# Block mixing differential attention and bidirectional mLSTM branches over 1024 tokens

A Trainium2 kernel in Tile, and a series of changes to it. Each change is traced through the code, then its result is given.

The kernel normalises `x`, splits it into high and low fp32r parts, and projects it with weights that pass through small slot groups in `wpool` (`raw=2`, `wH=3`, `wL=3`, `gt=1`). Eight attention heads run first, then four mLSTM heads in chunks of 256 tokens. Gated branch outputs and gate values go to the DRAM tiles `self.ya`, `self.yb` and `self.tg`, and the mixing passes read them back. After a short set-up, the work is first collected as `Unit` objects by `Weaver`, which merges lists by estimated time and keeps the order inside each list and lane. PE runs its instructions in that emitted order under `tc.manual_schedule`, while Tile adds the waits, gives out the slots and schedules the other engines.

## The inputs

The reference program's inputs, by name, type and shape:

~~~text
x: float32 [1, 1024, 1024]
positions: int32 [1, 1024]
norm_g: float32 [1, 1024]
w_in: float32 [1, 1024, 11280]
ml_gate_b: float32 [1, 4, 4]
ml_conv_w: float32 [1, 5, 2048]
ml_norm_g: float32 [1, 4, 256]
da_lambda: float32 [1, 4, 64]
da_subln_g: float32 [1, 128]
gate_b: float32 [1, 2, 1024]
w_branch_a: float32 [1, 1024, 1024]
w_branch_b: float32 [1, 1024, 1024]
w_out: float32 [1, 1024, 1024]
final_g: float32 [1024]
~~~

## The kernel

This version passes the check below. Parts that the changes do not touch are left out, as marked.

~~~python
import numpy as np
import concourse.bass as bass
import concourse.tile as tile
from concourse import mybir
from concourse.masks import make_identity
F32 = mybir.dt.float32
F32R = mybir.dt.float32r
I32 = mybir.dt.int32
AF = mybir.ActivationFunctionType
ALU = mybir.AluOpType
AX = mybir.AxisListType
S = 1024
D = 1024
EPS = 1e-6
NH_A, DH = 4, 256
NH_B = 8
L = 256
NC = S // L
NB = L // 128
LAMBDA_INIT = 0.8 - 0.6 * float(np.exp(-0.0))
OFF = dict(aq=0, ak=1024, av=2048, ao=3072, az=4096, ag=5120, bq=5136, bk=6160, bv=7184, bz=8208, ga=9232, gb=10256)
PI = float(np.pi)
def two_pi_parts():
    full = 2.0 * np.pi
    p1 = np.floor(full * 2.0 ** 9) / 2.0 ** 9
    p2 = np.floor((full - p1) * 2.0 ** 21) / 2.0 ** 21
    p3 = float(np.float32(full - p1 - p2))
    return float(p1), float(p2), p3
INF = 1.0e9
FILL = (2, 0, 0, 0, 0, 0, 0, 3, 2, 0, 1, 0, 1, 0)
MM = 0.214
TP = 0.109
LAG = dict(Th=2.5, Sh=1.7, PVh=4.9, Mh=8.3, Fh=4.5, qk=5.3, T=6.8, PV=3.9, M=0.3, F=1.4, TTh=2.0, TT=1.8, POh=1.0,
           PO=1.5, Wh=2.4, W=22.0, STh=2.1, ST=4.9, th=1.7, t=4.5, aq=1.4, outh=8.1, out=30.4, G=3.9)
class Unit:
    __slots__ = ("cost", "fn", "keys", "tag", "hold", "name", "after", "lane")
    def __init__(self, cost, fn, keys=(), tag=None, hold=0.0, name=None, after=(), lane=0):
        self.cost, self.fn, self.keys = cost, fn, keys
        self.tag, self.hold, self.name, self.after, self.lane = tag, hold, name, after, lane
def wide(t):
    return t.rearrange("p k e -> p (k e)").rearrange("p (k e) -> p k e", e=256)
class Weaver:
    def __init__(self):
        self.now, self.free, self.ends, self.banks, self.out, self.coming = 0.0, {}, {}, {}, [], set()
    def ready(self, u):
        t = 0.0
        for n, d in u.after:
            t = max(t, self.ends.get(n, INF if n in self.coming else 0.0) + d)
        if u.tag:
            held = sorted(self.free.get(u.tag, []))
            n = self.banks.get(u.tag, 1)
            if len(held) >= n:
                t = max(t, held[-n])
        return t
    def put(self, u):
        self.now = max(self.now, self.ready(u)) + u.cost
        if u.tag:
            self.free[u.tag] = (self.free.get(u.tag, []) + [self.now + u.hold])[-8:]
        if u.name:
            self.ends[u.name] = self.now
        self.out.append(u)
    def add(self, *units):
        for u in units:
            self.put(u)
    def weave(self, *lists):
        lanes = {}
        for i, un in enumerate(lists):
            total, c = sum(u.cost for u in un) or 1.0, 0.0
            for u in un:
                lanes.setdefault((i, u.lane), []).append((c / total, u))
                c += u.cost
        self.coming = {u.name for un in lists for u in un if u.name}
        heads = list(lanes.values())
        while heads:
            best = min(heads, key=lambda l: (max(self.ready(l[0][1]), self.now), l[0][0]))
            u = best.pop(0)[1]
            self.put(u)
            self.coming.discard(u.name)
            heads = [l for l in heads if l]
class Block:
    def __init__(self, tc, A):
        self.tc, self.nc, self.A = tc, tc.nc, A
        nc = self.nc
        self.v, self.a, self.p, self.t, self.q = nc.vector, nc.scalar, nc.gpsimd, nc.tensor, nc.sync
        self.wt = {}
        self.raws = {}
        for n in ("w1", "w2", "wy", "wr"):
            setattr(self, n, _Late(self, "_" + n))
        self.gc = {}
    def mm(self, out, pairs):
        n = len(pairs)
        for i, (l, r) in enumerate(pairs):
            self.t.matmul(out, lhsT=l, rhs=r, start=(i == 0), stop=(i == n - 1))
    def tr(self, out, in_):
        k = in_.shape[0]
        self.t.transpose(out, in_, self.ident[0:k, 0:k])
    def rsqrt(self, pool, ssq, scale, bias, name, bufs=1):
        shp = list(ssq.shape)
        t = lambda n: pool.tile(shp, F32, name=f"{name}_{n}", tag=f"rsq{n}{shp[1]}", bufs=bufs)
# ... lines 100 to 110 left out
    def col_src(self, key):
        kind = key[0]
        if kind == "w_in":
            return self.A["w_in"][0][:, key[1]:key[1] + 128]
        return self.A[kind][0][:, key[1]:key[1] + 128]
    def load_raw(self, key):
        if key in self.raws:
            return self.raws[key]
        raw = self.wpool.tile([128, 8, 128], F32, name="raw", tag="raw")
        if key[0] == "ag":
            src = self.A["w_in"][0][:, OFF["ag"]:OFF["ag"] + 16]
            self.q.dma_start(out=raw[:, :, 0:16], in_=src.rearrange("(k p) e -> p k e", p=128))
        elif key[0] in ("av", "bv"):
# ... lines 124 to 130 left out
    def load_w(self, key):
        if key in self.wt:
            return
        wH = self.wpool.tile([128, 8, 128], F32R, name="wH", tag="wH")
        wL = self.wpool.tile([128, 8, 128], F32R, name="wL", tag="wL")
# ... lines 136 to 178 left out
    PIECES = 8
    def proj(self, key, half, done, H=None, name=None):
        box = {}
        step = 24 // self.PIECES
        def piece(i):
            if i == 0:
                box["ps"] = self.psA.tile([128, 512], F32, name="pj", tag="pj", bufs=2)
# ... lines 186 to 197 left out
    def v_units(self, seg, n, done, after=()):
        box = {}
        def piece(s2, g):
            if g == 0:
                box["ps"] = self.psA.tile([128, 2, 256], F32, name="pj", tag="pj", bufs=2)
# ... lines 203 to 216 left out
    def bank(self, tag, shape=(128, 512)):
        return self.psB.tile(list(shape), F32, name=tag, tag=tag, bufs=self.banks[tag])
    def load_small(self, pool):
        A, q, cp = self.A, self.a, self.const
        self.posi = pool.tile([8, 128], I32, name="posi")
        q.dma_start(out=self.posi, in_=A["positions"].rearrange("o (t c) -> (o t) c", c=128))
        self.inv = pool.tile([128, 32], F32, name="inv")
        q.dma_start(out=self.inv, in_=A["inv_freq"].broadcast_to([128, 32]))
        self.gin = pool.tile([8, 128], F32, name="gin")
        q.dma_start(out=self.gin, in_=A["norm_g"].rearrange("o (t c) -> (o t) c", c=128))
    def load_rest(self, pool):
        A, q, cp = self.A, self.q, self.const
        self.rows = rows = pool.tile([105, 128], F32, name="rows")
# ... lines 230 to 233 left out
        self.lp = pool.tile([128, 4, 64], F32, name="lp")
        q.dma_start(out=self.lp, in_=A["da_lambda"].rearrange("o g c -> o (g c)").broadcast_to([128, 256])
                    .rearrange("p (g c) -> p g c", g=4))
        self.bias16 = cp.tile([16, 1], F32, name="bias16")
        q.dma_start(out=self.bias16, in_=A["ml_gate_b"].rearrange("o g (n u) -> (o g n) u", u=1))
    def norm_gain(self):
        ps = self.bank("T")
        self.tr(ps[:, 0:8], self.gin)
        self.g_in = self.const.tile([128, 8], F32, name="g_in")
        self.v.tensor_copy(self.g_in, ps[:, 0:8])
    def params(self):
# ... lines 245 to 247 left out
        cols = cp.tile([128, 105], F32, name="cols")
        v.tensor_copy(cols, ps[:, 0:105])
        self.gbh = cp.tile([128, 16], F32, name="gbh")
        v.tensor_scalar(out=self.gbh, in0=cols[:, 0:16], scalar1=0.5, scalar2=None, op0=ALU.mult)
        self.mlg = cp.tile([128, 8], F32, name="mlg")
# ... lines 253 to 255 left out
    def load_x(self, pool, half):
        if half == 0:
            self.xs = []
        for i in range(4 * half, 4 * half + 4):
            t = pool.tile([128, D], F32, name=f"x{i}")
            self.q.dma_start(out=t, in_=self.A["x"][0][i * 128:(i + 1) * 128, :])
            self.xs.append(t)
    def norm_x(self, pool, i):
        x = self.xs[i]
        ssq = pool.tile([128, 1], F32, name="ssqx", bufs=2)
        sq = pool.tile([128, D], F32, name="sq", bufs=2)
        self.a.activation(out=sq, in_=x, func=AF.Square, accum_out=ssq)
        rs = self.rsqrt(pool, ssq, 1.0 / D, EPS, f"rs{i}", bufs=2)
        self.v.tensor_scalar(out=x, in0=x, scalar1=rs[:, 0:1], scalar2=None, op0=ALU.mult)
    def transpose_block(self, i):
        if i == 0:
            pj = [self.psA.tile([128, 512], F32, name="pj", tag="pj", bufs=2) for _ in range(2)]
            self.xps = pj + [self.bank("T") for _ in range(6)]
        for k in range(8):
            self.tr(self.xps[k][:, i * 128:(i + 1) * 128], self.xs[i][:, k * 128:(k + 1) * 128])
    def transpose_x(self, k):
        ps = self.bank("T")
        for i in range(4):
            self.tr(ps[:, i * 128:(i + 1) * 128], self.xs[4 + i][:, k * 128:(k + 1) * 128])
        self.split_h(1, k, ps)
    def split_h(self, half, k, ps):
        g = self.g_in[:, k:k + 1]
        self.a.mul(self.hH[half][:, k, :], ps, g)
        self.v.scalar_tensor_tensor(out=self.hL[half][:, k, :], in0=ps, scalar=g,
                                    in1=self.hH[half][:, k, :].bitcast(F32), op0=ALU.mult, op1=ALU.subtract)
    def lam(self, pool):
        v, a = self.v, self.a
        lp = self.lp
        pr = pool.tile([128, 2, 64], F32, name="pr")
        v.tensor_tensor(out=pr, in0=lp[:, 0::2, :], in1=lp[:, 1::2, :], op=ALU.mult)
        sm = pool.tile([128, 2], F32, name="sm")
        v.tensor_reduce(out=sm, in_=pr, axis=AX.X, op=ALU.add)
        v_e = pool.tile([128, 2], F32, name="v_e")
        a.activation(out=v_e, in_=sm, func=AF.Exp)
        self.nlam = self.const.tile([128, 1], F32, name="nlam")
        v.scalar_tensor_tensor(out=self.nlam, in0=v_e[:, 1:2], scalar=-LAMBDA_INIT, in1=v_e[:, 0:1],
                               op0=ALU.add, op1=ALU.subtract)
    def angles(self, pool):
        v, a = self.v, self.a
        posf = pool.tile([8, 128], F32, name="posf")
# ... lines 301 to 303 left out
        pos = pool.tile([128, 8], F32, name="pos")
        v.tensor_copy(pos, ps[:, 0:8])
        t3 = lambda n: pool.tile([128, 8, 32], F32, name=n)
# ... lines 307 to 327 left out
        scol = pool.tile([128, 1], F32, name="scol")
# ... lines 329 to 332 left out
        for src in (cs, sn):
            rep = pool.tile([128, 8, 4, 32], F32, name="rep", bufs=2)
            v.tensor_copy(rep, src.unsqueeze(2).broadcast_to([128, 8, 4, 32]))
            self.reps.append(rep)
    def tables(self, i, g):
        if g == 0:
            t = self.tab.tile([128, S], F32, name=("cosT", "sinT")[i])
            setattr(self, ("cosT", "sinT")[i], t)
        dst = getattr(self, ("cosT", "sinT")[i])
        ps = self.bank("T")
        for k in range(4):
            self.tr(ps[:, k * 128:(k + 1) * 128], self.reps[i][:, 4 * g + k].rearrange("p a b -> p (a b)"))
        self.v.tensor_scalar(out=dst[:, g * 512:(g + 1) * 512], in0=ps, scalar1=self.scol[:, 0:1], scalar2=None, op0=ALU.mult)
    def ml_gates(self):
        A, v, a, p, q = self.A, self.v, self.a, self.p, self.q
        cp, pool = self.const, self.w2
        X = {}
        def load():
            X["hm"] = hm = pool.tile([128, 8, DH], F32, name="hm", tag="hm", bufs=1)
            X["sm"] = sm = pool.tile([128, S], F32, name="gb0", tag="gb0", bufs=1)
            X["slots"] = [hm[0:64, i, 0:L] for i in range(8)]
            X["used"] = 0
        def small(w):
            X["used"] += w
            return X["sm"][0:64, X["used"] - w:X["used"]]
        def products(half, part):
            if part == 0:
                X["ps"] = self.psA.tile([128, 512], F32, name="pj", tag="pj", bufs=2)
            if half == 0 and part == 0:
                X["gts"] = self.wpool.tile([128, 8, 128], F32, name="gts", tag="raw").rearrange("p k e -> p (k e)")[0:16]
# ... lines 363 to 374 left out
        def rows():
            gd = self.dram.tile([16, S], F32, name="gd")
# ... lines 377 to 407 left out
            gg = self.dram.tile([2, 4 * NC, L], F32, name="gg")
# ... lines 409 to 454 left out
        def columns():
            for nm, src in X["out"].items():
# ... lines 457 to 459 left out
                dst = cp.tile([128, 4 * NC, NB, 2], F32, name="gc_" + nm)
# ... lines 461 to 466 left out
            self.dec = cp.tile([128, 2, 32], F32, name="dec128")
# ... lines 468 to 473 left out
    def gate_units(self, seg, i):
        key = ("w_in", OFF[seg] + 128 * i)
        idx = (0 if seg == "ga" else 8) + i
        def done(half, ps):
            t = self.wpool.tile([128, 512], F32, name="gt", tag="gt")
            self.a.activation(out=t, in_=ps, func=AF.Tanh, scale=0.5, bias=self.gbh[:, idx:idx + 1])
            self.q.dma_start(out=self.tg[seg][i][:, half * 512:(half + 1) * 512], in_=t)
        return sum((self.proj(key, half, lambda ps, half=half: done(half, ps)) for half in range(2)), [])
    def da_proj(self, h, st):
# ... lines 483 to 486 left out
        def first(half, pa):
            c = slice(half * 512, (half + 1) * 512)
            m = [w1.tile([128, 512], F32, name=f"m{i}", tag=f"m{i}", bufs=1) for i in range(2)]
            st["m"] = m
            v.tensor_tensor(out=m[0], in0=pa, in1=self.cosT[:, c], op=ALU.mult)
            v.tensor_tensor(out=m[1], in0=pa, in1=self.sinT[:, c], op=ALU.mult)
        def second(half, pb):
            c = slice(half * 512, (half + 1) * 512)
            if half == 0:
                st["k"] = w1.tile([128, 2, S], F32R, name="kst", tag="kst", bufs=2)
            qH = w1.tile([128, 2, 512], F32R, name="qH", tag="qH", bufs=3)
            qL = w1.tile([128, 2, 512], F32R, name="qL", tag="qL", bufs=3)
            st["q", half] = (qH, qL)
            m = st["m"]
            hl = w1.tile([128, 4, 512], F32R, name="hl", tag="hl", bufs=1)
# ... lines 502 to 508 left out
            dr = self.dram.tile([4, 4, 32, 512], F32, name="stk", tag="stk", bufs=2)
# ... lines 510 to 517 left out
        def zz(half, ps):
            st["g", half] = g = w1.tile([128, 512], F32, name="zg", tag="zg", bufs=2)
            a.activation(out=g, in_=ps, func=AF.Tanh, scale=0.5)
            v.scalar_tensor_tensor(out=g, in0=g, scalar=1.0, in1=ps, op0=ALU.add, op1=ALU.mult)
# ... lines 522 to 529 left out
    def da_v(self, n, sts):
        a, v, w1 = self.a, self.v, self.w1
        def done(s2, ps):
            for i, st in enumerate(sts):
                if s2 == 0:
                    st["v"] = tuple(w1.tile([128, 8, 128], F32R, name=f"v{x}", tag=f"v{x}", bufs=3) for x in "HL")
                vH, vL = (x[:, 2 * s2:2 * s2 + 2, :] for x in st["v"])
                src = ps[:, :, 128 * i:128 * i + 128]
                a.copy(vH, src)
                v.tensor_tensor(out=vL, in0=src, in1=vH.bitcast(F32), op=ALU.subtract)
        return self.v_units("bv", n, done, ((("PV", 2 * n - 2, 3, 1), 0.0),))
    def da_parts(self, h, st):
        v, a, p, q, w1 = self.v, self.a, self.p, self.q, self.w1
        def scores(t, j):
            if t == 0 and j == 0:
                st["Z"] = w1.tile([128, 2, 8], F32, name="Z", tag="Z", bufs=2)
                st["ms"] = w1.tile([128, 8], F32, name="ms", tag="ms", bufs=2)
                st["att"] = w1.tile([128, S], F32, name="att", tag="att", bufs=1)
            qH, qL = st["q", t // 4]
            c = slice((t % 4) * 128, (t % 4) * 128 + 128)
            Z = st["Z"]
# ... lines 551 to 555 left out
            nm = w1.tile([128, 1], F32, name="nm", tag="nm", bufs=3)
            v.tensor_reduce(out=nm, in_=ps, axis=AX.X, op=ALU.max, negate=True)
            e = w1.tile([128, S], F32, name=f"e{j}", tag=f"e{j}", bufs=2 if j == 0 else 1)
            a.activation(out=e, in_=ps, func=AF.Exp, bias=nm[:, 0:1], accum_out=Z[:, j, t:t + 1])
            st["e", j] = e
            if j == 1:
                e0 = st["e", 0]
                r = w1.tile([128, 1], F32, name="r", tag="r", bufs=1)
# ... lines 564 to 567 left out
        def transposes(t, g):
            pt = st["p", t]
            s = slice((t % 2) * 128, (t % 2) * 128 + 128)
            if t % 2 == 0:
                st["pT", t // 2, g] = (w1.tile([128, 4, 256], F32R, name="pH", tag="pH", bufs=2),
                                       w1.tile([128, 4, 256], F32R, name="pL", tag="pL", bufs=2))
            pH, pL = st["pT", t // 2, g]
            ps = self.bank("T", (128, 4, 128))
            for i in range(4):
                self.tr(ps[:, i, :], pt[:, (4 * g + i) * 128:(4 * g + i + 1) * 128])
            a.copy(pH[:, :, s], ps)
            v.tensor_tensor(out=pL[:, :, s], in0=ps, in1=pH[:, :, s].bitcast(F32), op=ALU.subtract)
        def pv(t2, g):
            vH, vL = st["v"]
            if g == 0:
                st["pv"] = self.bank("PV")
            ps = st["pv"]
            pH, pL = st.pop(("pT", t2, g))
            for i in range(4):
                k = 4 * g + i
                for m, (l, r) in enumerate(((vH, pH), (vH, pL), (vL, pH))):
                    self.t.matmul(ps[:, 0:256], lhsT=l[:, k, :], rhs=r[:, i, :], start=(k == 0 and m == 0), stop=(k == 7 and m == 2))
            if g == 1:
                a.copy(st["att"][:, t2 * 256:(t2 + 1) * 256], ps[:, 0:256])
        def squares(t2):
            pt = self.bank("PV")
            for i in range(2):
                t = 2 * t2 + i
                self.tr(pt[:, i * 128:(i + 1) * 128], st["att"][:, t * 128:(t + 1) * 128])
            for i in range(2):
                t = 2 * t2 + i
                x = pt[:, i * 128:(i + 1) * 128]
                a.activation(out=x, in_=x, func=AF.Square, accum_out=st["ms"][:, t:t + 1])
            if t2 == 3:
                zz = w1.tile([128, 8], F32, name="zz", tag="zz", bufs=1)
# ... lines 603 to 610 left out
        def finish():
            rs = st["rs"]
            ps = self.bank("PV")
            self.tr(ps[0:8, 0:128], rs)
            rb = w1.tile([128, 512], F32, name="rb", tag="rb", bufs=1)
            rows = rb[0:8, 0:128]
            a.copy(rows, ps[0:8, 0:128])
            st["rsd"] = dr = self.dram.tile([8, 128], F32, name="rsd", tag="rsd", bufs=2)
            q.dma_start(out=dr, in_=rows)
            st["rb"] = rb
            spread(0)
        def spread(half):
            src = st["rsd"][4 * half:4 * half + 4].rearrange("(o t) c -> o (t c)", o=1).broadcast_to([128, 512])
            q.dma_start(out=st["rb"], in_=src)
        def scale(half):
            g = st["g", half]
            v.scalar_tensor_tensor(out=g, in0=g, scalar=self.subln, in1=st["rb"], op0=ALU.mult, op1=ALU.mult)
            q.dma_start(out=self.yb[h][:, half * 512:(half + 1) * 512], in_=g)
            if half == 0:
                st["rb"] = w1.tile([128, 512], F32, name="rb", tag="rb", bufs=1)
                spread(1)
        return dict(
            S=lambda t, j: Unit(4 * MM, lambda: scores(t, j), tag="S", hold=LAG["Sh"], name=("S", h, t, j), after=((("qk", h), LAG["qk"]),)),
            T=lambda t, g: Unit(4 * TP, lambda: transposes(t, g), tag="T", hold=LAG["Th"], name=("T", h, t, g),
                                after=((("S", h, t, 1), LAG["T"]),)),
            PV=lambda t2, g: Unit(12 * TP, lambda: pv(t2, g), tag="PV" if g == 0 else None, hold=LAG["PVh"], name=("PV", h, t2, g),
                                  after=((("T", h, 2 * t2 + 1, g), LAG["PV"]),)),
            M=lambda t2: Unit(2 * TP, lambda: squares(t2), tag="PV", hold=LAG["Mh"], name=("M", h, t2),
                              after=((("PV", h, t2, 1), LAG["M"]), (("z", h if t2 == 3 else -1), 0.0))),
            G=lambda half: Unit(0.0, lambda: scale(half), name=("G", h, half)),
            F=lambda: Unit(TP, finish, tag="PV", hold=LAG["Fh"], after=((("M", h, 3), LAG["F"]),)))
    @staticmethod
    def da_cycle(cur, prev, t):
        before = cur if t > 0 else prev
        un = []
        if cur:
            un.append(cur["S"](t, 0))
        own = cur if t >= 4 else prev
        if own and t % 2 == 0:
            un.append(own["M"]((t // 2 - 2) % 4))
        if prev and t in (4, 5):
            un.append(prev["G"](t - 4))
        own = cur if t >= 3 else prev
        pair = ((t - 1) // 2 - 1) % 4
        if own and t % 2 == 1:
            un += [own["PV"](pair, 0), own["PV"](pair, 1)]
        if before:
            un.append(before["T"]((t - 1) % 8, 0))
        if cur:
            un.append(cur["S"](t, 1))
        if prev and t == 3:
            un.append(prev["F"]())
        if before:
            un.append(before["T"]((t - 1) % 8, 1))
        return un
    def ml_proj(self, n, st):
        v, a, p, q, w2 = self.v, self.a, self.p, self.q, self.w2
        def qk(seg, i, half, ps):
            if half == 0:
                raw = w2.tile([128, S + 4], F32, name="cin", tag="cin", bufs=1)
# ... lines 671 to 673 left out
                if i == 0:
                    st[seg] = tuple(w2.tile([128, 2, S], F32R, name=f"{seg}{x}", tag=f"{seg}{x}", bufs=1) for x in "HL")
            raw = st["cin"]
            a.copy(raw[:, 2 + half * 512:2 + (half + 1) * 512], ps)
            if half == 0:
                return
            base = (0 if seg == "aq" else 8) + 2 * n + i
            if seg == "ak":
                acc = w2.tile([128, S], F32, name="acc", tag="acc", bufs=2)
                st["kf", i] = acc
            else:
                acc = w2.tile([128, 8, DH], F32, name="hm", tag="hm", bufs=1).rearrange("p a b -> p (a b)")[:, 0:S]
# ... lines 686 to 689 left out
            th = w2.tile([128, S], F32, name="th", tag="th", bufs=1)
            a.activation(out=th, in_=acc, func=AF.Tanh, scale=0.5)
            v.scalar_tensor_tensor(out=acc, in0=th, scalar=1.0, in1=acc, op0=ALU.add, op1=ALU.mult)
            H, Lo = st[seg]
            a.copy(H[:, i, :], acc)
            p.tensor_tensor(out=Lo[:, i, :], in0=acc, in1=H[:, i, :].bitcast(F32), op=ALU.subtract)
        def vv(s2, ps):
            if s2 == 0:
                st["v"] = tuple(w2.tile([128, 8, DH + 2], F32R, name=f"v{x}", tag=f"v{x}", bufs=1) for x in "HL")
                p.memset(st["v"][0][:, :, DH:DH + 2].bitcast(F32), 1.0)
                p.memset(st["v"][1][:, :, DH:DH + 2].bitcast(F32), 0.0)
            vH, vL = st["v"]
            o = lambda x: x[:, 2 * s2:2 * s2 + 2, 0:DH]
            a.copy(o(vH), ps)
            v.tensor_tensor(out=o(vL), in0=ps, in1=o(vH).bitcast(F32), op=ALU.subtract)
        def oo(i, half, ps):
            if half == 0:
                st["g", i] = w2.tile([128, S], F32, name="gA", tag="gA", bufs=2)
            a.activation(out=st["g", i][:, half * 512:(half + 1) * 512], in_=ps, func=AF.Tanh, scale=0.5)
        def zz(i, half, ps):
            g = st["g", i][:, half * 512:(half + 1) * 512]
            tz = self.wpool.tile([128, 512], F32, name="tz", tag="gt")
            a.activation(out=tz, in_=ps, func=AF.Tanh, scale=0.5)
            v.scalar_tensor_tensor(out=tz, in0=tz, scalar=1.0, in1=ps, op0=ALU.add, op1=ALU.mult)
            v.scalar_tensor_tensor(out=g, in0=g, scalar=1.0, in1=tz, op0=ALU.add, op1=ALU.mult)
        key = lambda seg, i: ("w_in", OFF[seg] + 256 * n + 128 * i)
        un = self.v_units("av", n, vv, ((("PO", n - 1, 7), 0.0),))
        for seg in ("ak", "aq"):
            for i in range(2):
                for half in range(2):
                    un += self.proj(key(seg, i), half, lambda ps, seg=seg, i=i, half=half: qk(seg, i, half, ps), name=(seg, n))
        oz = []
        for i in range(2):
# ... lines 723 to 727 left out
    def ml_core(self, n, st):
        v, a, p, q, w2 = self.v, self.a, self.p, self.q, self.w2
        gc = self.gc
        row = lambda c: n * NC + c
        loc = {}
        def prep():
            st["gb"] = []
            for d in range(2):
                t = w2.tile([128, S], F32, name=f"gb{d}", tag=f"gb{d}", bufs=1)
                q.dma_start(out=t, in_=self.gg[d, n * NC:(n + 1) * NC, :].rearrange("(o c) t -> o (c t)", o=1)
                            .broadcast_to([128, S]))
                st["gb"].append(t)
            st["ssq"] = w2.tile([128, 8], F32, name="ssq", tag="ssq", bufs=2)
        def weigh(c, d):
            kH = w2.tile([128, NB, DH], F32R, name="kwH", tag="kwH", bufs=1)
            kL = w2.tile([128, NB, DH], F32R, name="kwL", tag="kwL", bufs=1)
            both = 0 < c < NC - 1
            if both and d == 0:
                pt = loc["kn"][:, c - 1]
            else:
                pt = self.bank("T", (128, NB, DH))
                for b in range(NB):
                    for i in range(2):
                        s = c * L + b * 128
                        self.tr(pt[:, b, i * 128:(i + 1) * 128], st["kf", i][:, s:s + 128])
            if both and d == 1:
                if c == NC - 2:
                    loc["kn"] = w2.tile([128, NC - 2, NB, DH], F32, name="kn", tag="th", bufs=1)
                a.copy(loc["kn"][:, c - 1], pt)
            for b in range(NB):
                w = gc["ws"][:, row(c), b, d:d + 1]
                a.mul(kH[:, b, :], pt[:, b], w)
                v.scalar_tensor_tensor(out=kL[:, b, :], in0=pt[:, b], scalar=w, in1=kH[:, b, :].bitcast(F32),
                                       op0=ALU.mult, op1=ALU.subtract)
            loc["kw"] = (kH, kL)
        def state(c, d, i):
            vH, vL = st["v"]
            kH, kL = loc["kw"]
            to = c + 1 if d == 0 else c - 1
            prev = loc.get(("C", d, c))
            if i == 0:
                loc["C", d, to] = w2.tile([128, 2, DH + 2], F32, name=f"C{d}", tag=f"C{d}", bufs=2 if d == 0 else 3)
            C = loc["C", d, to]
            ps = self.bank("T")
            k = slice(i * 128, (i + 1) * 128)
            pairs = []
            for b in range(NB):
                s = c * NB + b
                pairs += [(kH[:, b, k], vH[:, s, :]), (kH[:, b, k], vL[:, s, :]), (kL[:, b, k], vH[:, s, :])]
            self.mm(ps[:, 0:DH + 2], pairs)
            if prev is None:
                v.tensor_copy(C[:, i, :], ps[:, 0:DH + 2])
            else:
                v.scalar_tensor_tensor(out=C[:, i, :], in0=prev[:, i, :], scalar=self.dec[:, d, row(c):row(c) + 1],
                                       in1=ps[:, 0:DH + 2], op0=ALU.mult, op1=ALU.add)
        def split(c):
            for d in range(2):
                if (d, c) in ((0, 0), (1, NC - 1)):
                    continue
                C = loc["C", d, c]
                CH = w2.tile([128, 2, DH + 2], F32R, name=f"CH{d}", tag=f"CH{d}", bufs=1)
                CL = w2.tile([128, 2, DH + 2], F32R, name=f"CL{d}", tag=f"CL{d}", bufs=1)
                a.copy(CH, C)
                p.tensor_tensor(out=CL, in0=C, in1=CH.bitcast(F32), op=ALU.subtract)
                loc["CS", d] = (CH, CL)
        def t_tile(c, b):
            tt = c * NB + b
            if tt == 0:
                split(0)
                st["h"] = w2.tile([128, 8, DH], F32, name="hm", tag="hm", bufs=1)
            ts = slice(tt * 128, tt * 128 + 128)
            qH, qL = st["aq"]
            kH, kL = st["ak"]
            dirs = [d for d in range(2) if (c > 0 if d == 0 else c < NC - 1)]
            S_ps = self.bank("SS")
            cs = slice(c * L, (c + 1) * L)
            pairs = []
            for i in range(2):
                pairs += [(qH[:, i, ts], kH[:, i, cs]), (qH[:, i, ts], kL[:, i, cs]), (qL[:, i, ts], kH[:, i, cs])]
            self.mm(S_ps[:, 0:L], pairs)
            inter = self.bank("I", (128, 2, 512))
            for d in dirs:
                CH, CL = loc["CS", d]
                pairs = []
                for i in range(2):
                    pairs += [(qH[:, i, ts], CH[:, i, :]), (qH[:, i, ts], CL[:, i, :]), (qL[:, i, ts], CH[:, i, :])]
                self.mm(inter[:, d, 0:DH + 2], pairs)
            den = w2.tile([128, 2], F32, name="den", tag="den", bufs=2)
            Ws = []
            for d in range(2):
                lo, hi = (0, (b + 1) * 128) if d == 0 else (b * 128, L)
                W = w2.tile([128, L], F32, name=f"W{d}", tag=f"W{d}", bufs=2)
# ... lines 820 to 823 left out
                sg = 1 if d == 0 else -1
                p.affine_select(out=dg, in_=dg, pattern=[[-sg, 128]], compare_op=ALU.is_ge, fill=0.0, base=0,
                                channel_multiplier=sg)
                v.scalar_tensor_tensor(out=W[:, lo:hi], in0=S_ps[:, lo:hi], scalar=1.0 / 64.0, in1=W[:, lo:hi],
                                       op0=ALU.mult, op1=ALU.mult, accum_out=den[:, d:d + 1])
                Ws.append(W)
            si = gc["sint"][:, row(c), b, :]
            t2 = lambda nm: w2.tile([128, 2], F32, name=nm, tag=nm, bufs=2)
            ds = slice(dirs[0], dirs[-1] + 1)
            qn = t2("qn")
            v.tensor_tensor(out=qn[:, ds], in0=inter[:, ds, DH], in1=si[:, ds], op=ALU.mult)
            v.tensor_tensor(out=den[:, ds], in0=den[:, ds], in1=qn[:, ds], op=ALU.add)
            ab = t2("ab")
# ... lines 837 to 857 left out
        def transposes(tt):
            Wc = loc.pop(("W", tt))
            pt = self.bank("T", (128, 4, 128))
            for i in range(NB):
                self.tr(pt[:, i, :], Wc[:, i * 128:(i + 1) * 128])
            WH = w2.tile([128, NB, 128], F32R, name="WH", tag="WH", bufs=2)
            WL = w2.tile([128, NB, 128], F32R, name="WL", tag="WL", bufs=2)
            a.copy(WH, pt[:, 0:NB])
            v.tensor_tensor(out=WL, in0=pt[:, 0:NB], in1=WH.bitcast(F32), op=ALU.subtract)
            loc["WT", tt] = (WH, WL)
        def pv(tt):
            vH, vL = st["v"]
            WH, WL = loc.pop(("WT", tt))
# ... lines 871 to 878 left out
            sq = w2.tile([128, DH], F32, name="sqh", tag="sqh", bufs=1)
# ... lines 880 to 884 left out
        def out(i, half):
            ps = self.bank("T")
            for k in range(4):
                self.tr(ps[:, k * 128:(k + 1) * 128], st["h"][:, 4 * half + k, i * 128:(i + 1) * 128])
            g = st["g", i]
            c = slice(half * 512, (half + 1) * 512)
            v.scalar_tensor_tensor(out=g[:, c], in0=ps, scalar=self.mlg[:, 2 * n + i:2 * n + i + 1], in1=g[:, c],
                                   op0=ALU.mult, op1=ALU.mult)
            if half == 1:
                q.dma_start(out=self.ya[2 * n + i], in_=g)
        TT = lambda t: Unit(2 * TP, lambda: transposes(t), tag="T", hold=LAG["TTh"], name=("TT", n, t), lane="P",
                            after=((("t", n, t), LAG["TT"]),))
        PO = lambda t: Unit(6 * TP, lambda: pv(t), tag="PO", hold=LAG["POh"], name=("PO", n, t), lane="P",
                            after=((("TT", n, t), LAG["PO"]),))
        def W_(c, d):
            kept = d == 0 and 0 < c < NC - 1
            return Unit(0.0 if kept else 4 * TP, lambda: weigh(c, d), tag=None if kept else "T", hold=LAG["Wh"],
                        name=("W", n, c, d), lane="W",
                        after=((("ak", n), LAG["W"]), (("t", n, c * NB - 1 if d == 0 else -1), 0.0)))
        ST = lambda c, d, i: Unit(6 * TP, lambda: state(c, d, i), tag="T", hold=LAG["STh"], lane="W",
# ... lines 905 to 926 left out
    def load_y(self, src, i, slot):
        raw = self.wy.tile([128, S], F32, name="yraw", tag="yraw", bufs=2)
        self.q.dma_start(out=raw, in_=src[i])
        h, l = slot("H"), slot("L")
        self.a.copy(h, raw)
        self.v.tensor_tensor(out=l, in0=raw, in1=h.bitcast(F32), op=ALU.subtract)
        return h, l
    def slot(self, which, dt=F32R):
        pool, bufs = {"yb": (self.wy, 16), "mb": (self.wy, 8), "r": (self.wr, 16)}[which]
        return pool.tile([128, S], dt, name="sl_" + which, tag=which, bufs=bufs)
    def mix_units(self, seg, st):
        v, a, p, q = self.v, self.a, self.p, self.q
        def start(i):
            t = self.wy.tile([128, S], F32, name="tgl", tag="tgl", bufs=2)
            q.dma_start(out=t, in_=self.tg[seg][i])
            st["tg"] = t
            if seg == "gb":
                st["m", i] = self.slot("mb", F32)
            else:
                w = "r" if i < 4 else "mb" if i < 7 else "yb"
                st["mix", i] = (self.slot(w), self.slot(w))
# ... lines 948 to 967 left out
    def load_wo(self, k, st, which):
        row = self.A["w_out"][0][k * 128:(k + 1) * 128, :]
        flat = lambda t: t.rearrange("p k e -> p (k e)")
        if which == "w":
            raw, h, l = (flat(self.wpool.tile([128, 8, 128], dt, name=f"wo{n}", tag=n))
                         for n, dt in (("raw", F32), ("wH", F32R), ("wL", F32R)))
        else:
            raw = self.wy.tile([128, D], F32, name="yraw", tag="yraw", bufs=2)
# ... lines 976 to 981 left out
    def out_units(self, st):
        v, a, p, q, A = self.v, self.a, self.p, self.q, self.A
        def begin():
            st["fg"] = self.slot("yb", F32)
            q.dma_start(out=st["fg"], in_=A["final_g"].rearrange("(o d) -> o d", o=1).broadcast_to([128, D]))
        def load(t):
            x = self.wy.tile([128, D], F32, name="xr", tag="tgl", bufs=2)
            q.dma_start(out=x, in_=A["x"][0][t * 128:(t + 1) * 128, :])
            st["x", t] = x
            st["ssq", t] = self.wy.tile([128, 3], F32, name="ssqo", tag="ssqo", bufs=2)
        cuts = lambda t: (0, 512, 1024) if t < 7 else (0, 512, 768, 1024)
        def piece(t, i, g):
# ... lines 994 to 998 left out
            if g == 0:
                st["ps"] = self.psA.tile([128, 512], F32, name="pj", tag="pj", bufs=2)
# ... lines 1001 to 1009 left out
            sq = self.wy.tile([128, D], F32, name="sqo", tag="yraw", bufs=2)
# ... lines 1011 to 1014 left out
            if i == n - 2:
                part = self.wy.tile([128, 1], F32, name="part", tag="part", bufs=2)
# ... lines 1017 to 1031 left out
    def build(self):
        tc = self.tc
        opened = {}
        def enter(name, attr, **k):
            def f():
                cm = tc.tile_pool(name=name, bufs=1, reuse_waits="tile", **k)
                setattr(self, "_" + attr, cm.__enter__())
                setattr(self, attr, _Late(self, "_" + attr))
                opened[name] = cm
            setattr(self, attr, _Late(self, "_" + attr))
            return Unit(0.0, f)
        def banks(name, **b):
            e = enter(name, "psB", space=bass.MemoryType.PSUM)
            return Unit(0.0, lambda: (setattr(self, "banks", b), e.fn()))
        def leave(*names):
            return Unit(0.0, lambda: [opened.pop(name).__exit__(None, None, None) for name in names])
        do = lambda f, cost=0.0: Unit(cost, f)
        pool = lambda *x, **k: tc.tile_pool(*x, **k)
        with pool(name="const", bufs=1) as self.const, \
# ... lines 1051 to 1053 left out
                tc.manual_schedule(engines={mybir.EngineType.PE}):
            self.wpool = _Pool(wp, dict(raw=2, wH=3, wL=3, gt=1))
            dt = lambda n: [self.dram.tile([128, S], F32, name=f"{n}{i}") for i in range(8)]
            self.tg = {"ga": dt("tga"), "gb": dt("tgb")}
            self.ya, self.yb = dt("ya"), dt("yb")
            self.ident = self.const.tile([128, 128], F32, name="ident")
            make_identity(self.nc, self.ident)
            self.mhalf = self.const.tile([128, 8], F32, name="mhalf")
            self.v.memset(self.mhalf, -0.5)
            gq = [("gb", i) for i in range(8)] + [("ga", i) for i in range(8)]
            fill = lambda m: sum((self.gate_units(*gq.pop(0)) for _ in range(m)), [])
            def begin():
                self.hH = [self.hpool.tile([128, 8, 512], F32R, name=f"hH{i}") for i in range(2)]
                self.hL = [self.hpool.tile([128, 8, 512], F32R, name=f"hL{i}") for i in range(2)]
                keys = [g[0].keys[0] for g in (g0, g1)]
                self.load_x(self.p0, 0)
                self.load_small(self.p0)
# ... lines 1071 to 1077 left out
                self.load_w(keys[0])
            sts = [dict() for _ in range(NH_B)]
            stm = [dict() for _ in range(NH_A)]
            st3 = {}
            w = Weaver()
            w.add(enter("h", "hpool", side="right"), enter("tab", "tab"), enter("p0", "p0"), banks("ps0", T=6), do(begin))
            k = self.PIECES
            g0, g1 = fill(1), fill(1)
            w.add(*[do(lambda i=i: self.transpose_block(i), 8 * TP) for i in range(4)])
            w.add(do(lambda: [self.split_h(0, k, self.xps[k]) for k in range(8)]))
            w.add(do(lambda: ([self.norm_x(self.p0, i) for i in range(4, 8)], self.params())))
            tx = [do(lambda k=k: self.transpose_x(k), 4 * TP) for k in range(8)]
            w.add(*g0[:k], *g1[:k], *tx)
            w.add(do(lambda: (self.angles(self.p0), self.lam(self.p0))), *g0[k:], *g1[k:])
            w.add(*[do(lambda i=i, g=g: self.tables(i, g), 4 * TP) for i in range(2) for g in range(2)])
            w.add(leave("ps0", "p0"), enter("w1", "w1"), banks("ps1", S=2, T=1, PV=1))
            w.banks.update(S=2)
            qk, z = zip(*[self.da_proj(h, sts[h]) for h in range(NH_B)])
            c = len(qk[0]) // 2
            w.add(*qk[0][:c], *z[0], *qk[0][c:], *self.da_v(0, sts[0:2]))
            prev = None
            for h in range(NH_B):
                cur = self.da_parts(h, sts[h])
                main = sum((self.da_cycle(cur, prev, t) for t in range(8)), [])
                ahead = qk[h + 1] if h + 1 < NH_B else []
                if h + 1 == NH_B:
                    nxt = fill(FILL[h]) + z[h]
                elif h % 2 == 1:
                    nxt = ahead + self.da_v((h + 1) // 2, sts[h + 1:h + 3]) + fill(FILL[h])
                else:
                    nxt = z[h - 1] + ahead + fill(FILL[h]) + z[h] if h else ahead + fill(FILL[0])
                w.weave(main, nxt)
                prev = cur
            end = sum((self.da_cycle(None, prev, t) for t in range(6)), [])
            w.weave(end[:-3], fill(FILL[8]))
            more, c = fill(1), self.PIECES // 2
            w.add(*more[:c], end[-3], *more[c:2 * c], end[-2], *more[2 * c:3 * c], end[-1], *more[3 * c:])
            w.add(leave("ps1", "w1", "tab"))
            w.add(enter("w2", "w2"), banks("ps2", T=2, SS=1, PO=1, I=1))
            w.banks.update(T=2)
            gl, gmm, late = self.ml_gates()
            w.add(*gl, *fill(FILL[9]), *gmm)
            for n in range(NH_A):
                pr, oz = self.ml_proj(n, stm[n])
                core, tail, out = self.ml_core(n, stm[n])
                cut = len(pr) * 2 // 3
                w.weave(late, pr[:cut])
                w.add(*pr[cut:])
                w.weave(core, oz + fill(FILL[10 + n]))
                late = tail + out
            rest = fill(len(gq))
            cut = len(rest) // 4
            w.weave(late, rest[:cut])
            w.add(leave("ps2", "w2"), enter("wy", "wy"))
            yb = lambda x: self.slot("yb")
            loads = [do(lambda k=k: st3.__setitem__(("gb", k), self.load_y(self.yb, k, yb)), 1.0) for k in range(8)]
            w.weave(loads, rest[cut:])
            w.add(leave("h"), enter("wr", "wr", side="right"))
            passB = self.mix_units("gb", st3)
            r = lambda x: self.slot("r")
            loads = [do(lambda k=k: st3.__setitem__(("ga", k), self.load_y(self.ya, k, r)), 1.0) for k in range(4)]
            w.add(*passB[:len(passB) // 2])
            w.weave(loads, passB[len(passB) // 2:])
            w.add(*[do(lambda k=k: st3.__setitem__(("ga", k), self.load_y(self.ya, k, yb))) for k in range(4, 8)])
            passA = self.mix_units("ga", st3)
            loads = [do(lambda k=k: self.load_wo(k, st3, "yb"), 1.0) for k in range(3)]
            k = len(passA) // 2
            w.add(*passA[:k])
            w.weave(loads, passA[k:2 * k - 2 * self.PIECES])
            w.add(*[do(lambda k=k: self.load_wo(k, st3, "w")) for k in (3, 4)])
            w.add(*passA[2 * k - 2 * self.PIECES:])
            w.add(*[do(lambda k=k: self.load_wo(k, st3, "r")) for k in (5, 6, 7)])
            w.add(*self.out_units(st3))
# ... lines 1151 to 1153 left out
class _Pool:
    def __init__(self, pool, bufs):
        self.pool, self.bufs = pool, bufs
    def tile(self, shape, dt, name=None, tag=None):
        return self.pool.tile(shape, dt, name=name, tag=tag, bufs=self.bufs[tag])
class _Late:
    def __init__(self, owner, attr):
        self.owner, self.attr = owner, attr
    def tile(self, *x, **k):
        return getattr(self.owner, self.attr).tile(*x, **k)
_INS = ["x", "positions", "norm_g", "w_in", "ml_gate_b", "ml_conv_w", "ml_norm_g", "da_lambda", "da_subln_g", "gate_b",
        "w_branch_a", "w_branch_b", "w_out", "final_g"]
def kernel(**inputs):
# ... lines 1167 to 1170 left out
    def add(name, a):
        arrays[f"in_{name}_dram"] = a
        args[name] = nc.dram_tensor(f"in_{name}_dram", a.shape, mybir.dt.from_np(a.dtype), kind="ExternalInput").ap()
# ... lines 1174 to 1176 left out
    args["out"] = nc.dram_tensor("out_dram", (1, S, D), F32, kind="ExternalOutput").ap()
# ... lines 1178 to 1182 left out
~~~

## The check

Each version is built for the chip and then run in the instruction-level simulator with its race detector on. The run must end, and the outputs must be finite and agree with the reference within bounds. A version can fail by a data race (a PSUM bank conflict among them), a semaphore race, a deadlock, NaN or inf, wrong values, a read of memory that it has not written, or a refusal by the build. The simulator fills memory that was never written with NaN and refuses most reads of bytes that still belong to an earlier tile. Tile gives a tile its slot at its first write; tiles of one tag take their slots in the order in which the code first writes them, while other ready work may be reordered; a deadlock over slots is found when the kernel is built.

## Change 1, to the kernel above

~~~diff
--- before.py
+++ after.py
@@ -1108,10 +1108,7 @@
                     nxt = z[h - 1] + ahead + fill(FILL[h]) + z[h] if h else ahead + fill(FILL[0])
                 w.weave(main, nxt)
                 prev = cur
-            end = sum((self.da_cycle(None, prev, t) for t in range(6)), [])
-            w.weave(end[:-3], fill(FILL[8]))
-            more, c = fill(1), self.PIECES // 2
-            w.add(*more[:c], end[-3], *more[c:2 * c], end[-2], *more[2 * c:3 * c], end[-1], *more[3 * c:])
+            w.weave(sum((self.da_cycle(None, prev, t) for t in range(6)), []), fill(2))
             w.add(leave("ps1", "w1", "tab"))
             w.add(enter("w2", "w2"), banks("ps2", T=2, SS=1, PO=1, I=1))
             w.banks.update(T=2)
~~~

The change emits the last head's closing `da_cycle` units in one `weave` with `fill(2)`, instead of placing the final three by hand among the pieces of a third gate projection. Two things are to be checked: whether `finish`, `scale(0)` and `scale(1)` keep the order that the single `rb` slot needs, and whether later `fill` calls write every `self.tg` buffer left in `gq` before `mix_units` reads it.

`da_cycle(None, prev, t)` over `range(6)` yields nine units in the order M(2), T(7, 0), T(7, 1), PV(3, 0), PV(3, 1), M(3), F, G(0), G(1). All have the default lane, so `weave` takes them from one queue with `pop(0)`. `finish` writes `rb` and calls `spread(0)`. `scale(0)` reads `rb` on VectorE, then asks for a second `rb` tile with `bufs=1`. That tile gets the slot once the read is done, `spread(1)` fills it and `scale(1)` reads it. `leave("ps1", "w1", "tab")` follows the whole weave. One slot serves both halves in order.

`gq` starts with sixteen entries, and `fill` removes each with `pop(0)`. The calls take 1 and 1, `FILL[0]` = 2, `FILL[7]` = 3, the literal 2, `FILL[9]` = 0, and 1 + 0 + 1 + 0 for `FILL[10 + n]`, eleven in all. `rest = fill(len(gq))` takes the other five, and both parts of `rest` are added before `mix_units`. Each gate's `done` writes both 512-column halves, so every `self.tg` buffer is full before its load.

Verdict: it passes the check.

Result: the version passed the check.

## Change 2, on top of change 1

~~~diff
--- before.py
+++ after.py
@@ -27,7 +27,7 @@
     p3 = float(np.float32(full - p1 - p2))
     return float(p1), float(p2), p3
 INF = 1.0e9
-FILL = (2, 0, 0, 0, 0, 0, 0, 3, 2, 0, 1, 0, 1, 0)
+FILL = (2, 0, 0, 0, 0, 0, 0, 3, 3, 1, 1, 0, 1, 0)
 MM = 0.214
 TP = 0.109
 LAG = dict(Th=2.5, Sh=1.7, PVh=4.9, Mh=8.3, Fh=4.5, qk=5.3, T=6.8, PV=3.9, M=0.3, F=1.4, TTh=2.0, TT=1.8, POh=1.0,
~~~

The change raises two entries of `FILL`, `FILL[8]` from 2 to 3 and `FILL[9]` from 0 to 1. Two things are to be checked: whether a gate projection placed between `gl` and `gmm` gets its `pj`, `raw`, `wH`, `wL` and `gt` slots without waiting on work emitted later, and whether the `fill` calls together still emit each of the sixteen `gq` entries once before `mix_units` reads `self.tg`.

`w.add(*gl, *fill(FILL[9]), *gmm)` now carries one gate, `("ga", 1)`, the tenth entry of `gq`. `w.add` emits its units as one run, so all its matmuls on `wH` and `wL` stand on PE ahead of `gmm`, and no other projection is split around them. Of the two `raw` slots, `ml_gates` takes one for `gts`, and the gate's single key needs one. The gate's `done` empties `pj` with a Tanh into `gt` and sends `gt` out by DMA. `tz` shares tag `gt` only from `ml_proj`, added later, so the earlier holder of that single slot is another gate tile, which leaves with its own DMA. Each slot comes back through work emitted earlier.

The closing weave in the version it starts from takes the literal `fill(2)`, so `FILL[8]` no longer sets a count. The calls take 1 + 1 + 2 + 3 + 2 + 1 + 1 + 0 + 1 + 0 = 12 entries. `rest = fill(len(gq))` takes the last four, and `pop(0)` hands out each entry once. `rest` is added completely before `mix_units`, so every `self.tg` buffer is written first.

Verdict: it passes the check.

Result: the version passed the check.

## Change 3, on top of change 2

~~~diff
--- before.py
+++ after.py
@@ -27,11 +27,11 @@
     p3 = float(np.float32(full - p1 - p2))
     return float(p1), float(p2), p3
 INF = 1.0e9
-FILL = (2, 0, 0, 0, 0, 0, 0, 3, 3, 1, 1, 0, 1, 0)
+FILL = (2, 0, 0, 0, 0, 0, 0, 3, 2, 1, 1, 0, 1, 0)
 MM = 0.214
 TP = 0.109
-LAG = dict(Th=2.5, Sh=1.7, PVh=4.9, Mh=8.3, Fh=4.5, qk=5.3, T=6.8, PV=3.9, M=0.3, F=1.4, TTh=2.0, TT=1.8, POh=1.0,
-           PO=1.5, Wh=2.4, W=22.0, STh=2.1, ST=4.9, th=1.7, t=4.5, aq=1.4, outh=8.1, out=30.4, G=3.9)
+LAG = dict(Th=2.5, Sh=1.7, PVh=4.9, Mh=8.3, Fh=4.5, qk=5.3, T=6.8, PV=3.9, M=0.3, F=1.4, TTh=1.2, TT=3.8, POh=0,
+           PO=1.9, Wh=3.8, W=22.0, STh=3.0, ST=4.5, th=0.6, t=4.5, aq=3.2, outh=7.1, out=35.8, G=3.9)
 class Unit:
     __slots__ = ("cost", "fn", "keys", "tag", "hold", "name", "after", "lane")
     def __init__(self, cost, fn, keys=(), tag=None, hold=0.0, name=None, after=(), lane=0):
@@ -648,8 +648,8 @@
         own = cur if t >= 4 else prev
         if own and t % 2 == 0:
             un.append(own["M"]((t // 2 - 2) % 4))
-        if prev and t in (4, 5):
-            un.append(prev["G"](t - 4))
+        if prev and t in (5, 6):
+            un.append(prev["G"](t - 5))
         own = cur if t >= 3 else prev
         pair = ((t - 1) // 2 - 1) % 4
         if own and t % 2 == 1:
~~~

The change lowers `FILL[8]`, retunes several `LAG` values and moves the previous head's `G(0)` and `G(1)` to steps 5 and 6 of `da_cycle`. Two things are to be checked: whether the two `zg` slots are read by `scale` before any `zz` emitted earlier must reuse them, and whether every head's `G(0)` and `G(1)` are emitted so that `self.yb` is fully written before `load_y`.

`zg` has `bufs=2`, one tile for each half of a head, and `scale(half)` is its last reader. `scale` issues one VectorE instruction and DMAs; its last PE input is the transpose in `finish`, which `da_cycle` still places at `t == 3`. The `LAG` entries that `da_parts` reads, from `Th` to `F`, keep their values. A `zz` that waits for a slot waits on no PE work moved by the diff.

For heads 0 to 6, `G(0)` and `G(1)` come from the next head's cycle, where `t` runs over `range(8)`, so steps 5 and 6 both occur. Head 7 has no next head. Its closing units come from `self.da_cycle(None, prev, t) for t in range(6)`, so `t` ends at 5. The test `if prev and t in (5, 6)` emits `prev["G"](0)` at step 5 and never `prev["G"](1)`.

`scale(1)` is the writer of columns 512 to 1023 of `self.yb[7]`, and it is missing. `load_y` then copies the whole buffer into `yraw`, so its DMA reads columns that were never written, which the simulator holds as NaN.

Verdict: it produces NaN or inf.

Result: the version produced NaN or inf.

~~~text
NonfiniteError: yb7_99 has 65536 nan elements, 50%
~~~

## Change 4, to the kernel above

~~~diff
--- before.py
+++ after.py
@@ -1110,8 +1110,8 @@
                 prev = cur
             end = sum((self.da_cycle(None, prev, t) for t in range(6)), [])
             w.weave(end[:-3], fill(FILL[8]))
-            more, c = fill(1), self.PIECES // 2
-            w.add(*more[:c], end[-3], *more[c:2 * c], end[-2], *more[2 * c:3 * c], end[-1], *more[3 * c:])
+            g0, k = fill(1), self.PIECES // 2
+            w.add(*g0[:k], end[-3], *g0[k:2 * k], end[-2], *g0[2 * k:3 * k], end[-1], *g0[3 * k:])
             w.add(leave("ps1", "w1", "tab"))
             w.add(enter("w2", "w2"), banks("ps2", T=2, SS=1, PO=1, I=1))
             w.banks.update(T=2)
~~~

The change renames two locals in `build` near the end of the attention heads, `more` to `g0` and `c` to `k`, keeping the units and their order. Two things are to be checked: whether `begin` sees the first gate projection's units in `g0` at the time its body runs, and whether the `wH` and `wL` slots that its `load_w` fills are released before later loads need them.

`begin` evaluates `keys = [g[0].keys[0] for g in (g0, g1)]` through a closure on `build`'s locals. `do(begin)` is added before `g0` is first bound, and `Weaver.put` appends the unit without calling its `fn`, so the body runs after the last binding. That binding is now the gate popped after 2 + 2 + 3 + 2 entries, `("ga", 1)`. `self.load_w(keys[0])` loads its weight first, and its matmuls stand around `end[-3]` to `end[-1]`, behind the main cycles of all eight heads.

`wH` has three slots, so two remain. The first two gates finish with them. Then comes `w.add(*qk[0][:c], *z[0], *qk[0][c:], ...)`. `second` uses the `st["m"]` that `first` made for the same half, so the cut falls between the halves, and both `qk` weights are read again after it.

`z[0]` needs a fourth slot. It waits for a `qk` weight, each `qk` weight waits for `qk[0][c:]`, and that stands behind `z[0]` in the manual PE order. The third slot waits for the end of the heads. Meanwhile `z[0]`'s `raw` tile cannot empty, the next weight fills the other `raw` slot, and the following load waits. The circle is closed.

Verdict: it deadlocks.

Result: the version deadlocked.

~~~text
DeadlockException: Deadlock detected!
Tile wH_637 (needed by I-641, InstTensorCopy from kernel.py::154) is waiting for a slot of tag 'wH' (without tag= or offset=, a tile's tag is its name) of pool 'wts' (bufs=3); all of that tag's slots are held by wH_214, wH_372, wH_602.
Tile raw_829 (needed by I-830, InstDMACopy from kernel.py::126) is waiting for a slot of tag 'raw' (without tag= or offset=, a tile's tag is its name) of pool 'wts' (bufs=2); all of that tag's slots are held by raw_639, raw_692.
If the tiles on a line above must be live at the same time, raise bufs= for their tag or give some of them another tag.
  line 1178, in kernel: with tile.TileContext(nc) as tc:
~~~
